# A change to a kernel

A Trainium2 kernel in Tile. Each change is traced through the code before it is run; then its result is given, and at the end why.

## The inputs

From the reference program:

~~~python
D_MODEL = 1024
BATCH = 1
SEQ = 256
DEPTH = 1
DEC_BATCH = 1
DEC_SEQ = 512
PAST_LEN = 128
HEAD_DIM = 64
N_HEADS_A = D_MODEL // (2 * HEAD_DIM)
N_HEADS_B = D_MODEL // (2 * HEAD_DIM)
N_KV_B = 2
GQA_GROUP = N_HEADS_B // N_KV_B
WIDTH_A = N_HEADS_A * HEAD_DIM
WIDTH_B = N_HEADS_B * HEAD_DIM
MIX_WIDTH = WIDTH_A + WIDTH_B
KV_WIDTH_B = N_KV_B * HEAD_DIM
IN_COLS = 3 * WIDTH_A + WIDTH_B + 2 * KV_WIDTH_B
DILATED_BRANCHES = ((128, 1), (512, 4), (2048, 16))
WINDOW_B = 128
BLOCK_B = 128
ROPE_THETA = 500000.0
ROPE_DIM = HEAD_DIM // 4
D_FF = 4 * D_MODEL
EPS = 1e-6
NEG_BIG = -1e30
kernel_name = "hymba_dilated_swa_encoder"
_drawn_inputs = setup_inputs
def setup_inputs(seed: int = 0) -> dict:
    key = jax.random.key(seed)
    ks = jax.random.split(key, 16)
    f32 = jnp.float32
    def gain(k, n):
        return 1.0 + 0.01 * jax.random.normal(k, (DEPTH, n), f32)
    return {
        "x_prompt": jax.random.normal(ks[0], (BATCH, SEQ, D_MODEL), f32),
        "x_sample": jax.random.normal(ks[1], (DEC_BATCH, DEC_SEQ, D_MODEL), f32),
        "norm_attn": gain(ks[2], D_MODEL),
        "w_in": jax.random.normal(ks[3], (DEPTH, D_MODEL, IN_COLS), f32) * D_MODEL ** -0.5,
        "q_norm_a": gain(ks[4], HEAD_DIM),
        "k_norm_a": gain(ks[5], HEAD_DIM),
        "q_norm_b": gain(ks[6], HEAD_DIM),
        "k_norm_b": gain(ks[7], HEAD_DIM),
        "sink_b": 0.5 * jax.random.normal(ks[8], (DEPTH, N_HEADS_B), f32),
        "out_norm_a": gain(ks[9], WIDTH_A),
        "out_norm_b": gain(ks[10], WIDTH_B),
        "w_o": jax.random.normal(ks[11], (DEPTH, MIX_WIDTH, D_MODEL), f32) * MIX_WIDTH ** -0.5,
        "norm_mlp": gain(ks[12], D_MODEL),
        "w_up": jax.random.normal(ks[13], (DEPTH, D_MODEL, D_FF), f32) * D_MODEL ** -0.5,
        "w_down": jax.random.normal(ks[14], (DEPTH, D_FF, D_MODEL), f32) * D_FF ** -0.5,
    }
def setup_inputs(seed=0):
    import zlib
    import numpy as np
    out = dict(_drawn_inputs(seed))
    spreads = {}
    factors = {'norm_attn': 4.259,
     'q_norm_a': 8.0,
     'k_norm_a': 8.0,
     'q_norm_b': 8.0,
     'k_norm_b': 8.0,
     'sink_b': 8.0,
     'out_norm_a': 8.0,
     'out_norm_b': 8.0,
     'norm_mlp': 7.547}
    for name, (base, spread) in spreads.items():
        noise = np.random.default_rng([zlib.crc32(name.encode()), seed]).standard_normal(out[name].shape)
        drawn = base * np.exp(spread * noise) if base else spread * noise
        out[name] = __import__('jax').numpy.asarray(drawn.astype(out[name].dtype))
    for name, factor in factors.items():
        out[name] = (out[name] * factor).astype(out[name].dtype)
    return out
~~~

## The kernel

This version passes the check below. Parts that the changes do not touch are left out, as marked.

~~~python
from contextlib import ExitStack
import concourse.bass as bass
import concourse.tile as tile
from concourse import mybir
from concourse._compat import with_exitstack
from concourse.masks import make_identity
F32 = mybir.dt.float32
F32R = mybir.dt.float32r
AF = mybir.ActivationFunctionType
ALU = mybir.AluOpType
AX = mybir.AxisListType
P = 128
D = 1024
HD = 64
NF = 32
FC = 4
EPS = 1e-6
# ... lines 18 to 24 stand in the diff
    sb = ctx.enter_context(tc.tile_pool(name="sb", bufs=1))
    ps = ctx.enter_context(tc.tile_pool(name="ps", bufs=1, space=bass.MemoryType.PSUM))
    def heap(shape, dt, name):
        return sb.tile(shape, dt, tag="heap", name=name, bufs=NHEAP)
    def acc(name):
        return ps.tile([P, 512], F32, tag="acc", name=name, bufs=4)
    def att(name):
        return ps.tile([P, 512], F32, tag="att", name=name, bufs=4)
    ident = sb.tile([P, P], F32, name="ident")
    make_identity(nc, ident)
# ... lines 35 to 47 stand in the diff
    def load_w(src, shape, name):
        with tc.high_priority(offset=600):
            raw = sb.tile(shape, F32, tag="raw", name=name + "r", bufs=3)
            hi = sb.tile(shape, F32R, tag="whi", name=name + "h", bufs=NW)
            lo = sb.tile(shape, F32R, tag="wlo", name=name + "l", bufs=NW)
# ... lines 53 to 68 stand in the diff
        nc.tensor.matmul(out, xh, wl, start=False, stop=False)
        nc.tensor.matmul(out, xl, wh, start=False, stop=stop)
    junk_n = [0]
    def junk(w=512):
# ... lines 73 to 79 stand in the diff
    def load_x(b):
        b.xT = []
        per = 1024 // b.n
        for u in range(8 // per):
# ... lines 84 to 123 stand in the diff
        sq = junk()[:, :w]
        nc.scalar.activation(sq, pt[:, :w], AF.Square, scale=rxt)
        sm = sb.tile([P, 3, 8], F32, tag="sm3", name=name + "s", bufs=4)
        nc.vector.reduce_sum(sm[:, 0, :nh], sq.rearrange("p (h d) -> p h d", d=HD), axis=AX.X)
        rsqrt_mean(sm[:, 2, :nh], sm[:, 0, :nh], HD, sm[:, 1, :nh])
        nc.gpsimd.tensor_scalar(sm[:, 0, :nh], sm[:, 2, :nh], rxt, None, op0=ALU.mult)
        qn = sb.tile([P, 8, HD], F32, tag="t2", name=name, bufs=NT2)
        nc.vector.tensor_mul(qn[:, :nh], pt[:, :w].rearrange("p (h d) -> p h d", d=HD),
                             sm[:, 0, :nh, None].to_broadcast([P, nh, HD]))
        return qn
    def rope(t, qn, parts, name):
        tmp = sb.tile([P, 2, 8, 16], F32, tag="rp", name=name, bufs=2)
        for h0, nh, g in parts:
            hs = slice(h0, h0 + nh)
            for i, tab in ((0, T1), (1, T2)):
                nc.gpsimd.tensor_tensor(tmp[:, i, hs], qn[:, hs, 0:16],
                                        tab[:, t, g, None, :].to_broadcast([P, nh, 16]), op=ALU.mult)
        h0, h1 = parts[0][0], parts[-1][0] + parts[-1][1]
        hs = slice(h0, h1)
        nc.gpsimd.tensor_sub(qn[:, hs, 0:8], tmp[:, 0, hs, 0:8], tmp[:, 1, hs, 8:16])
        nc.gpsimd.tensor_add(qn[:, hs, 8:16], tmp[:, 0, hs, 8:16], tmp[:, 1, hs, 0:8])
    def to_T(qn, npair, name):
        pt = att(name)
        for i in range(npair):
            nc.tensor.transpose(pt[:, i * P:(i + 1) * P],
                                qn[:, 2 * i:2 * i + 2].rearrange("p h d -> p (h d)"), ident)
        return pt
    def gained(hi, lo, src, g):
        nc.scalar.activation(hi, src, AF.Copy, scale=gv[:, g:g + 1])
        nc.vector.scalar_tensor_tensor(lo, src, gv[:, g:g + 1], hi.bitcast(F32),
                                       op0=ALU.mult, op1=ALU.subtract)
    def hilo(b, name):
        if b is P_:
            t = heap([P, 2, 2, b.n], F32R, name)
            return t[:, 0], t[:, 1]
        return [heap([P, 2, b.n], F32R, name + x) for x in "hl"]
    def evac_qkA(b, half):
        q = hilo(b, f"qA{b.nm}{half}")
        k = hilo(b, f"kA{b.nm}{half}")
# ... lines 163 to 172 stand in the diff
        def evac(t, pt):
            rxt = rx[:, b.t0 + t:b.t0 + t + 1]
            if tag is None:
                vt = heap([P, nh, 2, HD], F32R, f"{name}{t}")
            else:
                vt = sb.tile([P, nh, 2, HD], F32R, tag=tag, name=f"{name}{t}", bufs=4)
            v.append(vt)
            src = pt.rearrange("p (h d) -> p h d", d=HD)
            nc.scalar.activation(vt[:, :, 0], src, AF.Copy, scale=rxt)
            nc.vector.scalar_tensor_tensor(vt[:, :, 1], src, rxt, vt[:, :, 0].bitcast(F32),
                                           op0=ALU.mult, op1=ALU.subtract)
        return v, evac
    def evac_qB(b):
        q = [hilo(b, f"qB{b.nm}{i}") for i in range(2)]
# ... lines 187 to 196 stand in the diff
        k = (kk[:, 0], kk[:, 1])
        v, ev = evac_v(b, f"vB{b.nm}", 2, "vB")
# ... lines 199 to 282 stand in the diff
        if grp == 1:
            e = sb.tile([P, 4, 8], F32, tag="sink", name=f"e{b.nm}", bufs=1)
            nc.vector.tensor_sub(e[:, :b.nt], NM[:, ts, hs],
                                 nsink[:, None, :].to_broadcast([P, b.nt, 8]))
            nc.scalar.activation(e[:, :b.nt], e[:, :b.nt], AF.Exp)
            nc.vector.tensor_add(LS[:, ts, hs], LS[:, ts, hs], e[:, :b.nt])
        nc.vector.reciprocal(LS[:, ts, hs], LS[:, ts, hs])
        sm = sb.tile([P, 3, 4], F32, tag="smo", name=f"smo{b.nm}{grp}", bufs=2)
        for t in range(b.nt):
            o = b.o[grp][:, t]
            o3 = o.rearrange("p (h d) -> p h d", d=HD)
            nc.vector.tensor_mul(o3, o3, LS[:, b.t0 + t, hs, None].to_broadcast([P, 8, HD]))
            nc.scalar.activation(junk(), o, AF.Square, accum_out=sm[:, 0, t:t + 1])
# ... lines 296 to 308 stand in the diff
            h = sb.tile([P, b.nt, 512], F32, tag="o" + b.nm, name=f"h{b.nm}{n}", bufs=2)
            nc.sync.dma_start(
# ... lines 311 to 323 stand in the diff
        per = 1024 // b.n
        b.hn = [[heap([P, per, b.n], F32R, f"hn{b.nm}{u}{x}") for x in "hl"] for u in range(8 // per)]
        sm = sb.tile([P, 4, 4], F32, tag="smh", name=f"smh{b.nm}", bufs=2)
        for t in range(b.nt):
            for n in range(2):
# ... lines 329 to 383 stand in the diff
            hi = heap([P, D], F32R, f"wd{f}h")
            lo = heap([P, D], F32R, f"wd{f}l")
# ... lines 386 to 397 stand in the diff
    T1 = sb.tile([P, 4, 4, 16], F32, name="T1")
    T2 = sb.tile([P, 4, 4, 16], F32, name="T2")
    MA = sb.tile([P, 896], F32, name="MA")
    MB = sb.tile([P, 384], F32, name="MB")
    nsink = sb.tile([P, 8], F32, name="nsink")
    NM = sb.tile([P, 6, 16], F32, name="NM")
# ... lines 404 to 461 stand in the diff
    f = np.float32
    c = np.ascontiguousarray
    xs, xp = np.asarray(x_sample)[0], np.asarray(x_prompt)[0]
    w = np.asarray(w_in)[0]
    ar = {"x": np.concatenate([xs, xp], 0)}
    ar["xTs"] = c(xs.T.reshape(4, 2, P, 512).transpose(0, 2, 1, 3))
    ar["xTp"] = c(xp.T.reshape(2, 4, P, 256).transpose(0, 2, 1, 3))
    qa, ka, va = w[:, 0:512], w[:, 512:1024], w[:, 1024:1536]
    qb, kb, vb = w[:, 1536:2048], w[:, 2048:2176], w[:, 2176:2304]
    qb = qb.reshape(D, 2, 4, HD).transpose(0, 2, 1, 3).reshape(D, 512)
    cols = [np.concatenate([qa[:, :256], ka[:, :256]], 1), va,
            np.concatenate([qa[:, 256:], ka[:, 256:]], 1), qb]
    for i, m in enumerate(cols):
        ar[f"w_in{i}"] = c(m.reshape(4, 2, P, 512).transpose(0, 2, 1, 3))
    ar["w_in4"] = c(np.concatenate([kb, vb], 1).reshape(2, 4, P, 256).transpose(0, 2, 1, 3))
    ar["w_o"] = c(np.asarray(w_o)[0].reshape(4, 2, P, 2, 512).transpose(3, 0, 2, 1, 4))
    ar["w_up"] = c(np.asarray(w_up)[0].reshape(8, P, NF, P).transpose(2, 1, 0, 3))
    ar["w_down"] = c(np.asarray(w_down)[0])
    ar["gat"] = c(np.asarray(norm_attn)[0].reshape(8, P).T)
    ar["gqk"] = np.stack([np.asarray(g)[0] for g in (q_norm_a, k_norm_a, q_norm_b, k_norm_b)])
    ar["go"] = np.concatenate([np.asarray(out_norm_a)[0], np.asarray(out_norm_b)[0]])[None]
    ar["gm"] = np.asarray(norm_mlp)
    ar["sink"] = np.asarray(sink_b)
    inv = f(500000.0) ** (-np.arange(8, dtype=f) * f(2.0) / f(16))
    ang = np.arange(512, dtype=f)[:, None] * inv[None, :]
    cs = np.stack([np.cos(ang), np.sin(ang)]).astype(f)
    ar["rope"] = c(np.concatenate([cs, cs], -1).reshape(2, 4, P, 16).transpose(2, 0, 1, 3))
    d = np.arange(896)[None, :] - 384 - np.arange(P)[:, None]
    ad = np.abs(d)
    n = (ad <= 64) + 1 * ((d % 4 == 0) & (ad <= 256)) + 1 * (d % 16 == 0)
    ar["mA"] = np.where(n > 0, -np.log(np.maximum(n, 1)), BIG).astype(f)
    d = np.arange(384)[None, :] - P - np.arange(P)[:, None]
    ar["mB"] = np.where(np.abs(d) <= 128, 0.0, BIG).astype(f)
    return ar
def kernel(**inputs):
    import numpy as np
    import concourse.bacc as bacc
    from concourse.bass_utils import run_bass_kernel_spmd
    nc = bacc.Bacc("TRN2", target_bir_lowering=False, num_devices=1)
    arrays = _layouts(**inputs)
    aps = {n: nc.dram_tensor(n, v.shape, mybir.dt.from_np(v.dtype), kind="ExternalInput").ap()
           for n, v in arrays.items()}
    for n, s in (("yp", 256), ("ys", 512)):
        aps[n] = nc.dram_tensor(n, (s, D), F32, kind="ExternalOutput").ap()
    with tile.TileContext(nc) as tc:
# ... lines 507 to 509 left out
~~~

## The check

Each version is built for the chip and then run in the instruction-level simulator with its race detector on. The run must end, and the outputs must be finite and agree with the reference within bounds. A version can fail by a data race, a semaphore race, a deadlock, NaN or inf, wrong values, a read of memory that it has not written, or a refusal by the build. The simulator fills memory that was never written with NaN and refuses most reads of bytes that still belong to an earlier tile. Tile gives a tile its slot at its first write; tiles of one tag take their slots in the order in which the code first writes them, while other ready work may be reordered; a deadlock over slots is found when the kernel is built. The race detector takes semaphore waits and drains, with what follows from them, as order. Queue order serves between TensorE's matmuls and transposes, except in the row-tile case below; on another engine it does not order a compute instruction's write after an earlier compute instruction's read, whatever the distance. It also counts as data races, when nothing orders them, two engines on one PSUM bank and 32-partition quadrant, reads included; two matmuls from different row tiles of one tiling mode into one bank and quadrant; and two Pool instructions in which different Q7 cores both read or both write the same 16 partitions, the cores being counted from each operand's start partition. A wait on an engine's compute instruction covers its earlier compute instructions. Most reads of SBUF or PSUM bytes last written under another tensor's name are refused, padding included.

## Change 1, to the kernel above

~~~diff
--- before.py
+++ after.py
@@ -18,7 +18,11 @@
 BIG = 1e30
 NHEAP = 28
 NW = 3
-NT2 = 8
+NPR = 4
+LAT = 8.0
+MM, TR = 0.216, 0.109
+RATIO = 1.4, 1.4, 0.65, 1.1
+NT2 = 4
 @with_exitstack
 def tile_encoder(ctx: ExitStack, tc: tile.TileContext, a):
     nc = tc.nc
@@ -35,13 +39,43 @@
     mhalf = sb.tile([P, 8], F32, name="mhalf")
     nc.gpsimd.memset(mhalf, -0.5)
     rx = sb.tile([P, 6], F32, name="rx")
-    sx = sb.tile([P, 6], F32, name="sx")
+    ones = sb.tile([P, 1], F32, name="ones")
+    nc.gpsimd.memset(ones, 1.0)
     gat = sb.tile([P, 8], F32, name="gat")
     nc.sync.dma_start(gat, a["gat"])
     def rsqrt_mean(out, ss, n, tmp):
         w = ss.shape[-1]
         nc.vector.tensor_scalar(tmp, ss, 1.0 / n, EPS, op0=ALU.mult, op1=ALU.add)
         nc.gpsimd.tensor_tensor(out, tmp, mhalf[:, :w], op=ALU.pow)
+    clk = [0.0]
+    later = []
+    def tick(c):
+        clk[0] += c
+        while later and later[0][0] <= clk[0]:
+            later.pop(0)[1]()
+    def defer(dt, f):
+        later.append((clk[0] + dt, f))
+    def flush():
+        while later:
+            later.pop(0)[1]()
+    def run(s):
+        for c in s:
+            tick(c)
+    def pace(main, fill, ratio):
+        f = 0.0
+        for c in main:
+            tick(c)
+            f += c * ratio
+            while f > 0:
+                d = next(fill, 0)
+                if not d:
+                    break
+                tick(d)
+                f -= d
+    def until(fill, done):
+        while not done():
+            c = next(fill)
+            tick(c if c else 1.0)
     def split(raw, hi, lo):
         nc.scalar.activation(hi, raw, AF.Copy)
         nc.vector.tensor_sub(lo, raw, hi.bitcast(F32))
@@ -53,16 +87,25 @@
             nc.sync.dma_start(raw, src)
             split(raw, hi, lo)
         return hi, lo
-    def load_xT(src, k0, nk, n, name):
+    def load_xT(b, u, nk, n):
+        name = f"xT{b.nm}{u}"
         raw = sb.tile([P, nk, n], F32, tag="raw", name=name + "r", bufs=3)
         hi = heap([P, nk, n], F32R, name + "h")
         lo = heap([P, nk, n], F32R, name + "l")
-        nc.sync.dma_start(raw, src)
+        nc.sync.dma_start(raw, a["xT" + b.nm][u])
         for j in range(nk):
-            g = gat[:, k0 + j:k0 + j + 1]
+            k = u * nk + j
+            g = gat[:, k:k + 1]
             nc.scalar.activation(hi[:, j], raw[:, j], AF.Copy, scale=g)
             nc.vector.scalar_tensor_tensor(lo[:, j], raw[:, j], g, hi[:, j].bitcast(F32),
                                            op0=ALU.mult, op1=ALU.subtract)
+        if u == 0:
+            b.xq = sb.tile([P, nk, n], F32, tag="xq", name=name + "q", bufs=2)
+            nc.scalar.activation(b.xq, raw, AF.Square)
+        else:
+            sq = sb.tile([P, nk, n], F32, tag="xq", name=name + "q", bufs=2)
+            nc.scalar.activation(sq, raw, AF.Square)
+            nc.gpsimd.tensor_add(b.xq, b.xq, sq)
         return hi, lo
     def mm3(out, xh, xl, wh, wl, start, stop):
         nc.tensor.matmul(out, xh, wh, start=start, stop=False)
@@ -73,7 +116,8 @@
         junk_n[0] += 1
         return sb.tile([P, w], F32, tag="t2", name=f"junk{junk_n[0]}", bufs=NT2)
     class Batch:
-        pass
+        def __init__(self):
+            self.done = set()
     S_, P_ = Batch(), Batch()
     S_.n, S_.t0, S_.nt, S_.nm = 512, 0, 4, "s"
     P_.n, P_.t0, P_.nt, P_.nm = 256, 4, 2, "p"
@@ -84,40 +128,48 @@
             b.xT.append(None)
     def xT_unit(b, u):
         per = 1024 // b.n
-        src = a["xT" + b.nm][u]
-        b.xT[u] = load_xT(src, u * per, per, b.n, f"xT{b.nm}{u}")
+        b.xT[u] = load_xT(b, u, per, b.n)
     def xT_slice(b, k, t):
         per = 1024 // b.n
         h, l = b.xT[k // per]
         j = k % per
         return h[:, j, t * P:(t + 1) * P], l[:, j, t * P:(t + 1) * P]
     def x_stats(b):
+        per = 1024 // b.n
+        pt = att(f"xs{b.nm}")
         for t in range(b.nt):
-            raw = sb.tile([P, D], F32, tag="raw", name=f"xn{b.nm}{t}", bufs=3)
-            nc.sync.dma_start(raw, a["x"][(b.t0 + t) * P:(b.t0 + t + 1) * P, :])
-            nc.scalar.activation(raw, raw, AF.Square, accum_out=sx[:, b.t0 + t:b.t0 + t + 1])
-        s = slice(b.t0, b.t0 + b.nt)
-        tmp = sb.tile([P, 6], F32, tag="sm", name=f"rxt{b.nm}", bufs=4)
-        rsqrt_mean(rx[:, s], sx[:, s], D, tmp[:, :b.nt])
+            for j in range(per):
+                nc.tensor.matmul(pt[:, t:t + 1], b.xq[:, j, t * P:(t + 1) * P], ones,
+                                 start=(t == 0 and j == 0), stop=(t == b.nt - 1 and j == per - 1),
+                                 skip_group_check=True)
+        tmp = sb.tile([P, 4], F32, tag="sm", name=f"rxt{b.nm}", bufs=2)
+        nc.vector.tensor_scalar(tmp[:, :b.nt], pt[:, :b.nt], 1.0 / D, EPS, op0=ALU.mult, op1=ALU.add)
+        nc.gpsimd.tensor_tensor(rx[:, b.t0:b.t0 + b.nt], tmp[:, :b.nt], mhalf[:, :b.nt], op=ALU.pow)
     def project(b, c, width, evac, first=False):
         nk = 1024 // width
-        pts = [acc(f"pj{b.nm}{c}_{t}") for t in range(b.nt)]
+        per = 1024 // b.n
+        pts = None
         for u in range(8 // nk):
             if first:
-                per = 1024 // b.n
                 for v in range(u * nk // per, ((u + 1) * nk - 1) // per + 1):
                     if b.xT[v] is None:
                         xT_unit(b, v)
             wh, wl = load_w(a[f"w_in{c}"][u], [P, nk, width], f"wi{b.nm}{c}_{u}")
-            if first and u == 3:
-                x_stats(b)
+            if pts is None:
+                pts = [acc(f"pj{b.nm}{c}_{t}") for t in range(b.nt)]
             for t in range(b.nt):
                 for j in range(nk):
                     k = u * nk + j
                     xh, xl = xT_slice(b, k, t)
                     mm3(pts[t][:, :width], xh, xl, wh[:, j], wl[:, j], k == 0, k == 7)
+                yield 3 * nk * MM * width / 512
+        if first:
+            x_stats(b)
         for t in range(b.nt):
-            evac(t, pts[t])
+            f = evac(t, pts[t])
+            if f:
+                defer(LAT + 2 * t, f)
+        b.done.add(c)
     def head_norm(b, t, pt, nh, name):
         rxt = rx[:, b.t0 + t:b.t0 + t + 1]
         w = nh * HD
@@ -163,10 +215,12 @@
         def evac(t, pt):
             qn = head_norm(b, t, pt, 8, f"qn{b.nm}{half}_{t}")
             rope(t, qn, ((0, 4, 0), (4, 4, 1)), f"rp{b.nm}{half}_{t}")
-            pT = to_T(qn, 4, f"qT{b.nm}{half}_{t}").rearrange("p (i n) -> p i n", i=4)
-            ts = slice(t * P, (t + 1) * P)
-            gained(q[0][:, :, ts], q[1][:, :, ts], pT[:, 0:2], 0)
-            gained(k[0][:, :, ts], k[1][:, :, ts], pT[:, 2:4], 1)
+            def rest():
+                pT = to_T(qn, 4, f"qT{b.nm}{half}_{t}").rearrange("p (i n) -> p i n", i=4)
+                ts = slice(t * P, (t + 1) * P)
+                gained(q[0][:, :, ts], q[1][:, :, ts], pT[:, 0:2], 0)
+                gained(k[0][:, :, ts], k[1][:, :, ts], pT[:, 2:4], 1)
+            return rest
         return q, k, evac
     def evac_v(b, name, nh, tag):
         v = []
@@ -187,10 +241,12 @@
         def evac(t, pt):
             qn = head_norm(b, t, pt, 8, f"qnB{b.nm}_{t}")
             rope(t, qn, ((0, 8, 2),), f"rpB{b.nm}_{t}")
-            pT = to_T(qn, 4, f"qTB{b.nm}_{t}").rearrange("p (i n) -> p i n", i=4)
-            ts = slice(t * P, (t + 1) * P)
-            for i in range(2):
-                gained(q[i][0][:, :, ts], q[i][1][:, :, ts], pT[:, 2 * i:2 * i + 2], 2)
+            def rest():
+                pT = to_T(qn, 4, f"qTB{b.nm}_{t}").rearrange("p (i n) -> p i n", i=4)
+                ts = slice(t * P, (t + 1) * P)
+                for i in range(2):
+                    gained(q[i][0][:, :, ts], q[i][1][:, :, ts], pT[:, 2 * i:2 * i + 2], 2)
+            return rest
         return q, evac
     def evac_kvB(b):
         kk = heap([P, 2, b.n], F32R, f"kB{b.nm}")
@@ -199,84 +255,144 @@
         def evac(t, pt):
             qn = head_norm(b, t, pt, 2, f"knB{b.nm}_{t}")
             rope(t, qn, ((0, 2, 3),), f"rkB{b.nm}_{t}")
-            pT = to_T(qn, 1, f"kTB{b.nm}_{t}")
-            ts = slice(t * P, (t + 1) * P)
-            gained(k[0][:, ts], k[1][:, ts], pT[:, 0:P], 3)
             ev(t, pt[:, P:2 * P])
+            def rest():
+                pT = to_T(qn, 1, f"kTB{b.nm}_{t}")
+                ts = slice(t * P, (t + 1) * P)
+                gained(k[0][:, ts], k[1][:, ts], pT[:, 0:P], 3)
+            return rest
         return k, v, evac
-    def attend(b, pair, q, k, v, heads, kt, mask, col, sink):
-        nm = f"{b.nm}{pair}"
-        for g in range(b.nt // 2):
-            qts = (2 * g, 2 * g + 1)
-            lo_k = min(kt(qt)[0] for qt in qts)
-            hi_k = max(kt(qt)[1] for qt in qts)
-            PT = [[heap_pt(f"PT{nm}_{g}{j}{x}") for x in "hl"] for j in range(2)]
-            for qt in qts:
-                k0, k1 = kt(qt)
-                w = (k1 - k0) * P
-                sc = [att(f"sc{nm}_{qt}{j}") for j in range(2)]
-                for x, y in ((0, 0), (0, 1), (1, 0)):
-                    for j in range(2):
-                        pr = slice(j * HD, (j + 1) * HD)
-                        nc.tensor.matmul(sc[j][:, :w], q[x][pr, qt * P:(qt + 1) * P],
-                                         k[y][pr, k0 * P:k1 * P], start=(x + y == 0), stop=(x == 1))
+    def attend(b, groups):
+        small = b is P_
+        steps = [(G, i) for G in groups for i in range(2)]
+        state = {}
+        def scores(G, i):
+            nm, q, k, v, heads, g, kt, mask, col, sink = G
+            qt = 2 * g + i
+            k0, k1 = kt(qt)
+            w = (k1 - k0) * P
+            sc = [att(f"sc{nm}_{qt}{j}") for j in range(2)]
+            for x, y in ((0, 0), (0, 1), (1, 0)):
                 for j in range(2):
-                    h = heads[j]
-                    tt = sb.tile([P, 512], F32, tag="t2", name=f"pr{nm}_{qt}{j}", bufs=NT2)
-                    nm_ap = NM[:, b.t0 + qt, h:h + 1]
-                    nc.vector.tensor_tensor_reduce(
-                        tt[:, :w], sc[j][:, :w], mask(qt, k0, w), scale=1.0,
-                        scalar=BIG if sink is None else sink[:, h - 8:h - 7],
-                        op0=ALU.add, op1=ALU.min, accum_out=nm_ap)
-                    nc.scalar.activation(tt[:, :w], tt[:, :w], AF.Exp, bias=nm_ap, scale=-1.0,
-                                         accum_out=LS[:, b.t0 + qt, h:h + 1])
+                    pr = slice(j * HD, (j + 1) * HD)
+                    nc.tensor.matmul(sc[j][:, :w], q[x][pr, qt * P:(qt + 1) * P],
+                                     k[y][pr, k0 * P:k1 * P], start=(x + y == 0), stop=(x == 1))
+            tts = []
+            for j in range(2):
+                h = heads[j]
+                tt = sb.tile([P, 512], F32, tag="prob", name=f"pr{nm}_{qt}{j}", bufs=NPR)
+                nm_ap = NM[:, b.t0 + qt, h:h + 1]
+                nc.vector.tensor_tensor_reduce(
+                    tt[:, :w], sc[j][:, :w], mask(qt, k0, w), scale=1.0,
+                    scalar=BIG if sink is None else sink[:, h - 8:h - 7],
+                    op0=ALU.add, op1=ALU.min, accum_out=nm_ap)
+                nc.scalar.activation(tt[:, :w], tt[:, :w], AF.Exp, bias=nm_ap, scale=-1.0,
+                                     accum_out=LS[:, b.t0 + qt, h:h + 1])
+                tts.append(tt)
+            state[id(G), i] = tts
+            return 6 * MM * w / 512
+        def probs_T(G, i):
+            nm, q, k, v, heads, g, kt, mask, col, sink = G
+            qt = 2 * g + i
+            k0, k1 = kt(qt)
+            w = (k1 - k0) * P
+            lo_k = min(kt(2 * g)[0], kt(2 * g + 1)[0])
+            if i == 0:
+                if small:
+                    both = [heap([P, 2, 2, 256], F32R, f"PT{nm}_{g}{x}") for x in "hl"]
+                    PT = [[x[:, j] for x in both] for j in range(2)]
+                else:
+                    both = None
+                    PT = [[heap([P, 4, 256], F32R, f"PT{nm}_{g}{j}{x}") for x in "hl"] for j in range(2)]
+                state[id(G)] = PT, both
+            PT, both = state[id(G)]
+            tts = state[id(G), i]
+            qs = slice(i * P, (i + 1) * P)
+            ks = slice(k0 - lo_k, k1 - lo_k)
+            if small:
+                pt = att(f"pt{nm}_{qt}")
+                for j in range(2):
+                    for kb in range(2):
+                        nc.tensor.transpose(pt[:, (2 * j + kb) * P:(2 * j + kb + 1) * P],
+                                            tts[j][:, kb * P:(kb + 1) * P], ident)
+                src = pt.rearrange("p (i n) -> p i n", n=P)
+                hi, lo = (x.rearrange("p j k q -> p (j k) q")[:, :, qs] for x in both)
+                nc.scalar.activation(hi, src, AF.Copy)
+                nc.vector.tensor_sub(lo, src, hi.bitcast(F32))
+            else:
+                for j in range(2):
                     pt = att(f"pt{nm}_{qt}{j}")
-                    for i in range(k1 - k0):
-                        nc.tensor.transpose(pt[:, i * P:(i + 1) * P], tt[:, i * P:(i + 1) * P], ident)
+                    for n in range(k1 - k0):
+                        nc.tensor.transpose(pt[:, n * P:(n + 1) * P], tts[j][:, n * P:(n + 1) * P], ident)
                     src = pt[:, :w].rearrange("p (i n) -> p i n", n=P)
-                    qs = slice((qt - qts[0]) * P, (qt - qts[0] + 1) * P)
-                    ks = slice(k0 - lo_k, k1 - lo_k)
                     nc.scalar.activation(PT[j][0][:, ks, qs], src, AF.Copy)
                     nc.vector.tensor_sub(PT[j][1][:, ks, qs], src, PT[j][0][:, ks, qs].bitcast(F32))
+            return 2 * (k1 - k0) * TR
+        def values(G):
+            nm, q, k, v, heads, g, kt, mask, col, sink = G
+            PT, _ = state[id(G)]
+            lo_k = min(kt(2 * g)[0], kt(2 * g + 1)[0])
+            hi_k = max(kt(2 * g)[1], kt(2 * g + 1)[1])
             po = att(f"po{nm}_{g}")
             first = True
             for j in range(2):
                 for kb in range(lo_k, hi_k):
-                    use = [qt for qt in qts if kt(qt)[0] <= kb < kt(qt)[1]]
-                    q0, q1 = (use[0] - qts[0]) * P, (use[-1] - qts[0] + 1) * P
+                    use = [i for i in range(2) if kt(2 * g + i)[0] <= kb < kt(2 * g + i)[1]]
+                    q0, q1 = use[0] * P, (use[-1] + 1) * P
                     for x in range(2):
                         nc.tensor.matmul(po[:, 256 * j + q0:256 * j + q1], v(kb, j),
                                          PT[j][x][:, kb - lo_k, q0:q1], start=first,
                                          stop=(j == 1 and kb == hi_k - 1 and x == 1),
                                          skip_group_check=True)
                         first = False
-            oT = sb.tile([P, 512], F32, tag="t2", name=f"oT{nm}_{g}", bufs=NT2)
+            oT = sb.tile([P, 512], F32, tag="oT", name=f"oT{nm}_{g}", bufs=2)
             nc.scalar.activation(oT, po, AF.Copy)
+            state[id(G), "o"] = oT
+            return 4 * (hi_k - lo_k) * TR
+        def outs(G):
+            nm, q, k, v, heads, g, kt, mask, col, sink = G
+            oT = state[id(G), "o"]
             pb = att(f"pb{nm}_{g}")
             for i in range(4):
                 nc.tensor.transpose(pb[:, i * P:(i + 1) * P], oT[:, i * P:(i + 1) * P], ident)
             for j in range(2):
                 hc = col(heads[j])
                 nc.vector.reduce_sum(
-                    b.o[heads[j] // 8][:, qts[0]:qts[0] + 2, hc * HD:(hc + 1) * HD],
+                    b.o[heads[j] // 8][:, 2 * g:2 * g + 2, hc * HD:(hc + 1) * HD],
                     pb[:, 256 * j:256 * j + 256].rearrange("p (t x d) -> p t d x", t=2, x=2), axis=AX.X)
-    def heap_pt(name):
-        return heap([P, 4, 256], F32R, name)
-    def attend_A(b, half, q, k, v):
+            return 4 * TR
+        yield scores(*steps[0])
+        for n, (G, i) in enumerate(steps):
+            c = 0
+            if n + 1 < len(steps):
+                c += scores(*steps[n + 1])
+                yield c
+                c = 0
+            c += probs_T(G, i)
+            if i == 0 and n >= 2:
+                c += values(steps[n - 1][0])
+            if i == 1 and n >= 3:
+                c += outs(steps[n - 2][0])
+            yield c
+        yield values(groups[-1])
+        yield outs(groups[-1])
+    def groups_A(b, half, q, k, v):
         for pr in range(2):
             h0 = 4 * half + 2 * pr
-            attend(b, f"A{h0}", (q[0][:, pr], q[1][:, pr]), (k[0][:, pr], k[1][:, pr]),
-                   lambda kb, j, h0=h0: v[kb][:, h0 + j].rearrange("p x d -> p (x d)"),
-                   (h0, h0 + 1), lambda qt: (0, b.nt),
-                   lambda qt, k0, w: MA[:, 384 - P * qt:384 - P * qt + w], lambda h: h, None)
-    def attend_B(b, q, k, v):
+            for g in range(b.nt // 2):
+                yield (f"{b.nm}A{h0}", (q[0][:, pr], q[1][:, pr]), (k[0][:, pr], k[1][:, pr]),
+                       lambda kb, j, h0=h0: v[kb][:, h0 + j].rearrange("p x d -> p (x d)"),
+                       (h0, h0 + 1), g, lambda qt: (0, b.nt),
+                       lambda qt, k0, w: MA[:, 384 - P * qt:384 - P * qt + w], lambda h: h, None)
+    def groups_B(b, q, k, v):
         for pr in range(4):
             qq = q[pr // 2]
-            attend(b, f"B{pr}", (qq[0][:, pr % 2], qq[1][:, pr % 2]), k,
-                   lambda kb, j: v[kb][:, j].rearrange("p x d -> p (x d)"),
-                   (8 + pr, 12 + pr), lambda qt: (max(0, qt - 1), min(b.nt, qt + 2)),
-                   lambda qt, k0, w: MB[:, (k0 - qt + 1) * P:(k0 - qt + 1) * P + w],
-                   lambda h: h - 8, nsink)
+            for g in range(b.nt // 2):
+                yield (f"{b.nm}B{pr}", (qq[0][:, pr % 2], qq[1][:, pr % 2]), k,
+                       lambda kb, j: v[kb][:, j].rearrange("p x d -> p (x d)"),
+                       (8 + pr, 12 + pr), g, lambda qt: (max(0, qt - 1), min(b.nt, qt + 2)),
+                       lambda qt, k0, w: MB[:, (k0 - qt + 1) * P:(k0 - qt + 1) * P + w],
+                       lambda h: h - 8, nsink)
     def mix_norm(b, grp):
         ts = slice(b.t0, b.t0 + b.nt)
         hs = slice(8 * grp, 8 * grp + 8)
@@ -296,13 +412,16 @@
             rsqrt_mean(sm[:, 2, t:t + 1], sm[:, 0, t:t + 1], 512, sm[:, 1, t:t + 1])
             nc.vector.scalar_tensor_tensor(o, o, sm[:, 2, t:t + 1], go[:, 512 * grp:512 * grp + 512],
                                            op0=ALU.mult, op1=ALU.mult)
-            pt = att(f"mx{b.nm}{grp}{t}")
-            for i in range(4):
-                nc.tensor.transpose(pt[:, i * P:(i + 1) * P], o[:, i * P:(i + 1) * P], ident)
-            src = pt.rearrange("p (i n) -> p i n", n=P)
-            ks = slice(4 * grp, 4 * grp + 4)
-            nc.scalar.activation(b.mx[t][0][:, ks], src, AF.Copy)
-            nc.vector.tensor_sub(b.mx[t][1][:, ks], src, b.mx[t][0][:, ks].bitcast(F32))
+    def mix_T(b, grp, t):
+        o = b.o[grp][:, t]
+        m = heap([P, 2, 4, P], F32R, f"mx{b.nm}{grp}{t}")
+        b.mx[t, grp] = m
+        pt = att(f"mx{b.nm}{grp}{t}")
+        for i in range(4):
+            nc.tensor.transpose(pt[:, i * P:(i + 1) * P], o[:, i * P:(i + 1) * P], ident)
+        src = pt.rearrange("p (i n) -> p i n", n=P)
+        nc.scalar.activation(m[:, 0], src, AF.Copy)
+        nc.vector.tensor_sub(m[:, 1], src, m[:, 0].bitcast(F32))
     def out_proj(b):
         b.h = []
         for n in range(2):
@@ -311,13 +430,17 @@
                 h, a["x"][b.t0 * P:(b.t0 + b.nt) * P, n * 512:(n + 1) * 512].rearrange("(t p) d -> p t d", p=P))
             b.h.append(h)
         for n in range(2):
-            pts = [acc(f"wo{b.nm}{n}_{t}") for t in range(b.nt)]
+            pts = None
             for u in range(4):
                 wh, wl = load_w(a["w_o"][n, u], [P, 2, 512], f"wo{b.nm}{n}_{u}")
+                if pts is None:
+                    pts = [acc(f"wo{b.nm}{n}_{t}") for t in range(b.nt)]
                 for t in range(b.nt):
                     for j in range(2):
                         k = 2 * u + j
-                        mm3(pts[t], b.mx[t][0][:, k], b.mx[t][1][:, k], wh[:, j], wl[:, j], k == 0, k == 7)
+                        m = b.mx[t, k // 4]
+                        mm3(pts[t], m[:, 0, k % 4], m[:, 1, k % 4], wh[:, j], wl[:, j], k == 0, k == 7)
+                    yield 6 * MM
             for t in range(b.nt):
                 nc.vector.tensor_add(b.h[n][:, t], b.h[n][:, t], pts[t])
     def mlp_norm(b):
@@ -329,55 +452,73 @@
                 nc.scalar.activation(junk(), b.h[n][:, t], AF.Square, accum_out=sm[:, n, t:t + 1])
             nc.gpsimd.tensor_add(sm[:, 2, t:t + 1], sm[:, 0, t:t + 1], sm[:, 1, t:t + 1])
             rsqrt_mean(sm[:, 2, t:t + 1], sm[:, 2, t:t + 1], D, sm[:, 3, t:t + 1])
-            ts = slice(t * P, (t + 1) * P)
             for n in range(2):
                 hs = sb.tile([P, 512], F32, tag="t2", name=f"hs{b.nm}{t}{n}", bufs=NT2)
                 nc.vector.scalar_tensor_tensor(hs, b.h[n][:, t], sm[:, 2, t:t + 1],
                                                gm[:, 512 * n:512 * n + 512], op0=ALU.mult, op1=ALU.mult)
-                pt = att(f"hT{b.nm}{t}{n}")
-                for i in range(4):
-                    nc.tensor.transpose(pt[:, i * P:(i + 1) * P], hs[:, i * P:(i + 1) * P], ident)
-                for c in range(4 // per):
-                    src = pt[:, c * per * P:(c + 1) * per * P].rearrange("p (i n) -> p i n", n=P)
-                    hi, lo = b.hn[n * 4 // per + c]
-                    nc.scalar.activation(hi[:, :, ts], src, AF.Copy)
-                    nc.vector.tensor_sub(lo[:, :, ts], src, hi[:, :, ts].bitcast(F32))
-    def mlp():
-        for c in range(NF // FC):
-            us = [[heap([P, 2, 512], F32R, f"us{c}{i}{x}") for x in "hl"] for i in range(FC // 2)]
-            up = [heap([P, FC, 256], F32R, f"up{c}{x}") for x in "hl"]
-            for i in range(FC):
-                f = c * FC + i
-                wh, wl = load_w(a["w_up"][f], [P, 8, P], f"wu{f}")
-                for b in (S_, P_):
-                    per = 1024 // b.n
-                    pt = acc(f"u{f}{b.nm}")
-                    o = pt[:, :b.n]
-                    for k in range(8):
-                        hi, lo = (x[:, k % per] for x in b.hn[k // per])
-                        nc.tensor.matmul(o, wh[:, k], hi, start=(k == 0), stop=False)
-                        nc.tensor.matmul(o, wh[:, k], lo, start=False, stop=False)
-                        nc.tensor.matmul(o, wl[:, k], hi, start=False, stop=(k == 7))
-                    r = sb.tile([P, 512], F32, tag="t2", name=f"r{f}{b.nm}", bufs=NT2)[:, :b.n]
-                    r2 = sb.tile([P, 512], F32, tag="t2", name=f"q{f}{b.nm}", bufs=NT2)[:, :b.n]
-                    uh, ul = (us[i // 2][x][:, i % 2] if b is S_ else up[x][:, i] for x in range(2))
-                    nc.scalar.activation(r, o, AF.Relu)
-                    nc.scalar.activation(uh, r, AF.Square)
-                    nc.vector.tensor_mul(r2, r, r)
-                    nc.vector.tensor_sub(ul, r2, uh.bitcast(F32))
-            wd = [load_wd(c * FC + i) for i in range(FC)]
-            for b in (S_, P_):
-                for t in range(b.nt):
-                    ts = slice(t * P, (t + 1) * P)
-                    for n in range(2):
-                        pt = acc(f"y{c}{b.nm}{t}{n}")
-                        ns = slice(n * 512, (n + 1) * 512)
-                        for i in range(FC):
-                            uh, ul = (us[i // 2][x][:, i % 2, ts] if b is S_ else up[x][:, i, ts] for x in range(2))
-                            mm3(pt, uh, ul, wd[i][0][:, ns], wd[i][1][:, ns], i == 0, i == FC - 1)
-                        nc.vector.tensor_add(b.h[n][:, t], b.h[n][:, t], pt)
-                        if c == NF // FC - 1:
-                            nc.sync.dma_start(a["y" + b.nm][t * P:(t + 1) * P, ns], b.h[n][:, t])
+                defer(LAT + t, lambda t=t, n=n, hs=hs: mlp_T(b, t, n, hs))
+    def mlp_T(b, t, n, hs):
+        per = 1024 // b.n
+        ts = slice(t * P, (t + 1) * P)
+        pt = att(f"hT{b.nm}{t}{n}")
+        for i in range(4):
+            nc.tensor.transpose(pt[:, i * P:(i + 1) * P], hs[:, i * P:(i + 1) * P], ident)
+        for c in range(4 // per):
+            src = pt[:, c * per * P:(c + 1) * per * P].rearrange("p (i n) -> p i n", n=P)
+            hi, lo = b.hn[n * 4 // per + c]
+            nc.scalar.activation(hi[:, :, ts], src, AF.Copy)
+            nc.vector.tensor_sub(lo[:, :, ts], src, hi[:, :, ts].bitcast(F32))
+    def up(b, f, w, u):
+        per = 1024 // b.n
+        wh, wl = w
+        pt = acc(f"u{f}{b.nm}")
+        o = pt[:, :b.n]
+        for k in range(8):
+            hi, lo = (x[:, k % per] for x in b.hn[k // per])
+            nc.tensor.matmul(o, wh[:, k], hi, start=(k == 0), stop=False)
+            nc.tensor.matmul(o, wh[:, k], lo, start=False, stop=False)
+            nc.tensor.matmul(o, wl[:, k], hi, start=False, stop=(k == 7))
+        r = sb.tile([P, 512], F32, tag="prob", name=f"r{f}{b.nm}", bufs=NPR)[:, :b.n]
+        r2 = sb.tile([P, 512], F32, tag="t2", name=f"q{f}{b.nm}", bufs=NT2)[:, :b.n]
+        nc.scalar.activation(r, o, AF.Relu)
+        nc.scalar.activation(u[0], r, AF.Square)
+        nc.vector.tensor_mul(r2, r, r)
+        nc.vector.tensor_sub(u[1], r2, u[0].bitcast(F32))
+        return 24 * MM * b.n / 512
+    def chunk_tiles(c):
+        us = [[heap([P, 2, 512], F32R, f"us{c}{i}{x}") for x in "hl"] for i in range(FC // 2)]
+        up = [heap([P, FC, 256], F32R, f"up{c}{x}") for x in "hl"]
+        return {S_: [[us[i // 2][x][:, i % 2] for x in range(2)] for i in range(FC)],
+                P_: [[up[x][:, i] for x in range(2)] for i in range(FC)]}
+    def mlp_up(c, u, bs, ws=None):
+        for i in range(FC):
+            f = c * FC + i
+            w = ws[i] if ws else load_w(a["w_up"][f], [P, 8, P], f"wu{f}")
+            for b in bs:
+                yield up(b, f, w, u[b][i])
+    def mlp_down(c, u):
+        wd = [load_wd(c * FC + i) for i in range(FC)]
+        for b in (S_, P_):
+            for t in range(b.nt):
+                ts = slice(t * P, (t + 1) * P)
+                for n in range(2):
+                    pt = acc(f"y{c}{b.nm}{t}{n}")
+                    ns = slice(n * 512, (n + 1) * 512)
+                    for i in range(FC):
+                        uh, ul = (x[:, ts] for x in u[b][i])
+                        mm3(pt, uh, ul, wd[i][0][:, ns], wd[i][1][:, ns], i == 0, i == FC - 1)
+                    nc.vector.tensor_add(b.h[n][:, t], b.h[n][:, t], pt)
+                    if c == NF // FC - 1:
+                        nc.sync.dma_start(a["y" + b.nm][t * P:(t + 1) * P, ns], b.h[n][:, t])
+                    yield 3 * FC * MM
+    def load_wh(f):
+        with tc.high_priority(offset=300):
+            raw = sb.tile([P, 8, P], F32, tag="raw", name=f"wu{f}r", bufs=3)
+            hi = heap([P, 8, P], F32R, f"wu{f}h")
+            lo = heap([P, 8, P], F32R, f"wu{f}l")
+            nc.sync.dma_start(raw, a["w_up"][f])
+            split(raw, hi, lo)
+        return hi, lo
     def load_wd(f):
         with tc.high_priority(offset=300):
             raw = sb.tile([P, D], F32, tag="raw", name=f"wd{f}r", bufs=3)
@@ -386,12 +527,6 @@
             nc.sync.dma_start(raw, a["w_down"][f * P:(f + 1) * P, :])
             split(raw, hi, lo)
         return hi, lo
-    def start_batch(b):
-        load_x(b)
-        b.q0, b.k0, ev0 = evac_qkA(b, 0)
-        b.vA, evv = evac_v(b, f"vA{b.nm}", 8, None)
-        return ev0, evv
-    ev0, evv = start_batch(S_)
     gv = sb.tile([P, 4], F32, name="gv")
     gb = sb.tile([P, 4, 16], F32, name="gb")
     cc = sb.tile([P, 2, 4, 16], F32, name="cc")
@@ -404,58 +539,100 @@
     LS = sb.tile([P, 6, 16], F32, name="LS")
     def tables():
         for j in range(2):
-            nc.gpsimd.dma_start(gv[j * HD:(j + 1) * HD], a["gqk"].rearrange("g d -> d g"))
+            nc.sync.dma_start(gv[j * HD:(j + 1) * HD], a["gqk"].rearrange("g d -> d g"))
         for j in range(2):
             nc.gpsimd.memset(gv[j * HD:j * HD + 16], 1.0)
         for g in (0, 2):
             nc.vector.tensor_scalar(gv[:, g:g + 1], gv[:, g:g + 1], -(HD ** -0.5), None, op0=ALU.mult)
-        nc.gpsimd.dma_start(gb, a["gqk"][None, :, 0:16].to_broadcast([P, 4, 16]))
-        nc.gpsimd.dma_start(cc, a["rope"])
+        nc.sync.dma_start(gb, a["gqk"][None, :, 0:16].to_broadcast([P, 4, 16]))
+        nc.sync.dma_start(cc, a["rope"])
         for i, T in ((0, T1), (1, T2)):
             for t in range(4):
                 nc.vector.tensor_mul(T[:, t], gb, cc[:, i, t, None, :].to_broadcast([P, 4, 16]))
-        nc.gpsimd.dma_start(MA, a["mA"])
-        nc.gpsimd.dma_start(MB, a["mB"])
-        nc.gpsimd.dma_start(nsink, a["sink"].to_broadcast([P, 8]))
+        nc.sync.dma_start(MA, a["mA"])
+        nc.sync.dma_start(MB, a["mB"])
+        nc.sync.dma_start(nsink, a["sink"].to_broadcast([P, 8]))
         nc.vector.tensor_scalar(nsink, nsink, -1.0, None, op0=ALU.mult)
-    tables()
-    def qkv(b, ev0, evv, then):
+    def qkv(b):
+        b.xT = [None] * (b.n * 8 // 1024)
         b.o = [sb.tile([P, b.nt, 512], F32, tag="o" + b.nm, name=f"o{b.nm}{i}", bufs=2) for i in range(2)]
-        project(b, 0, 512, ev0, first=True)
-        project(b, 1, 512, evv)
-        then(0)
-        b.q1, b.k1, ev1 = evac_qkA(b, 1)
-        project(b, 2, 512, ev1)
-        then(1)
-        b.qB, evq = evac_qB(b)
-        project(b, 3, 512, evq)
-        b.kB, b.vB, evk = evac_kvB(b)
-        project(b, 4, 256, evk)
-        then(2)
-    def attention(b, i):
-        if i == 2:
-            attend_B(b, b.qB, b.kB, b.vB)
-        else:
-            attend_A(b, i, *((b.q1, b.k1) if i else (b.q0, b.k0)), b.vA)
-    def mix(b):
-        b.mx = [[heap([P, 8, P], F32R, f"mx{b.nm}{t}{x}") for x in "hl"] for t in range(b.nt)]
-        mix_norm(b, 0)
-        mix_norm(b, 1)
+        b.mx = {}
+        q0, k0, ev0 = evac_qkA(b, 0)
+        yield from project(b, 0, 512, ev0, first=True)
+        if b is S_:
+            tables()
+        b.vA, evv = evac_v(b, f"vA{b.nm}", 8, None)
+        yield from project(b, 1, 512, evv)
+        b.A0 = list(groups_A(b, 0, q0, k0, b.vA))
+        q1, k1, ev1 = evac_qkA(b, 1)
+        yield from project(b, 2, 512, ev1)
+        b.A1 = list(groups_A(b, 1, q1, k1, b.vA))
+        qB, evq = evac_qB(b)
+        yield from project(b, 3, 512, evq)
+        kB, vB, evk = evac_kvB(b)
+        yield from project(b, 4, 256, evk)
+        b.B = list(groups_B(b, qB, kB, vB))
+    def wait():
+        mark = later[-1] if later else None
+        while mark is not None and mark in later:
+            yield 0
+    def fills():
+        yield from qkv(S_)
+        yield from qkv(P_)
+    fill = fills()
+    until(fill, lambda: 1 in S_.done)
+    flush()
+    pace(attend(S_, S_.A0), fill, RATIO[0])
+    until(fill, lambda: 2 in S_.done)
+    flush()
+    pace(attend(S_, S_.A1), fill, RATIO[1])
+    until(fill, lambda: 4 in S_.done)
+    flush()
     go = heap([P, D], F32, "go")
-    nc.gpsimd.dma_start(go, a["go"].to_broadcast([P, D]))
-    qkv(S_, ev0, evv, lambda i: attention(S_, i))
-    qkv(P_, *start_batch(P_), lambda i: None)
-    mix(S_)
-    for i in range(3):
-        attention(P_, i)
-    mix(P_)
-    out_proj(S_)
-    gm = heap([P, D], F32, "gm")
-    nc.gpsimd.dma_start(gm, a["gm"].to_broadcast([P, D]))
-    mlp_norm(S_)
-    out_proj(P_)
+    nc.sync.dma_start(go, a["go"].to_broadcast([P, D]))
+    mix_norm(S_, 0)
+    pace(attend(S_, S_.B), fill, RATIO[2])
+    until(fill, lambda: 4 in P_.done)
+    mix_norm(S_, 1)
+    for grp in range(2):
+        for t in range(4):
+            defer(LAT * grp + 2 * t, lambda grp=grp, t=t: mix_T(S_, grp, t))
+    gm = sb.tile([P, D], F32, name="gm")
+    def fills2():
+        yield from wait()
+        yield from out_proj(S_)
+        nc.sync.dma_start(gm, a["gm"].to_broadcast([P, D]))
+        mlp_norm(S_)
+        yield from wait()
+        yield from mlp_up(0, u0, (S_,), w0)
+    fill = fills2()
+    pace(attend(P_, P_.A0), fill, RATIO[3])
+    pace(attend(P_, P_.A1), fill, RATIO[3])
+    mix_norm(P_, 0)
+    pace(attend(P_, P_.B), fill, RATIO[3])
+    mix_norm(P_, 1)
+    for grp in range(2):
+        for t in range(2):
+            defer(LAT * grp + 2 * t, lambda grp=grp, t=t: mix_T(P_, grp, t))
+    w0 = [load_wh(f) for f in range(FC)]
+    u0 = chunk_tiles(0)
+    n = 0
+    for c in fill:
+        tick(c if c else 1.0)
+        n += c
+        if c and not later:
+            break
+    run(out_proj(P_))
     mlp_norm(P_)
-    mlp()
+    for c in fill:
+        tick(c if c else 1.0)
+    flush()
+    run(mlp_up(0, u0, (P_,), w0))
+    run(mlp_down(0, u0))
+    for c in range(1, NF // FC):
+        u = chunk_tiles(c)
+        run(mlp_up(c, u, (S_, P_)))
+        run(mlp_down(c, u))
 def _layouts(x_prompt, x_sample, norm_attn, w_in, q_norm_a, k_norm_a, q_norm_b, k_norm_b,
              sink_b, out_norm_a, out_norm_b, w_o, norm_mlp, w_up, w_down):
     import numpy as np
~~~

### Trace

1. Hunks in order.
 - Constants: NPR=4, LAT, MM, TR and RATIO are new; NT2 goes 8→4, NHEAP stays 28.
 - `sx` goes, `ones` comes; a host clock (`tick`, `defer`, `pace`, `until`) orders the emission.
 - `load_xT` adds tag `xq` (2×[P,nk,n]). `x_stats` becomes fp32 matmuls into an `att` bank.
 - `project` becomes a generator, and `evac` returns deferred transposes.
 - `attend` is pipelined, with tags `prob` (4) and `oT` (2).
 - `mix_T` takes one heap tile per (t, grp). `out_proj` and the MLP become generators.
 - `load_wh` takes heap tiles; `gm` leaves the heap for its own tile.
 - `nc.gpsimd.dma_start` becomes `nc.sync.dma_start`; the driver is rewritten.

2. `x_stats`. `b.xq[:, j, t*P:(t+1)*P]` is [128,128] and `ones` is [128,1], so column t receives the token sums. Does one `start` at t=0, j=0 serve four columns? It clears the bank's bits, and columns 1 to 3 then find clear bits and overwrite. That is the first idiom which the Trainium skill's PSUM page allows. `ones` is written by `nc.gpsimd.memset(ones, 1.0)`. Pool reads `tmp` and `mhalf`, which are in SBUF, so PSUM stays off Pool.

3. `xq` slots. S holds `b.xq` and one `sq` at a time; P's two `xq` tiles together also need the slot of S's `b.xq`, which is freed by S's `x_stats`, emitted earlier. Two slots suffice.

4. Heap during S's A0: xT 8, vA 4, q0/k0 4, q1/k1 4, PT 8 = 28. Could qB make it 32? A0's main total is 26.06; ×1.4 = 36.5, which is 29 yields of 1.296. `until` had already taken one, so 30 of the 32 yields of projects 2 and 3 are used. qB comes after A0. In A1: xT 8 + vA 4 + q1/k1 4 + qB 4 + PT 8 = 28, and kB follows the last xT read. It closes at exactly 28.

5. Can `next(fill)` in `until` run off the end? P has 36 yields, 19 of them used in A1, so 17 remain = 22.03. S's B phase totals 35.63; ×0.65 = 23.16, and `next(fill, 0)` in `pace` exhausts the generator first. `4 in P_.done` holds on arrival.

6. SBUF, in bytes per partition.
 - heap 28×4096 = 114688; raw 12288; whi + wlo 24576: 151552.
 - t2 8192, xq 8192, prob 8192, oT 4096, gm 4096: 184320.
 - os 16384, op 8192: 208896. vB 4096, rp 2048: 215040.
 - T1 + T2 2048, MA 3584, MB 1536: 222208.
 - ident, cc, gb, NM, LS, sm3 and the small tiles are about 3072: 225280, or 220 KiB.

 The same sum before the change: t2 is 16384 and xq, prob, oT and gm are absent, giving about 208960 (204 KiB).

7. Which limit applies? The Trainium skill's SBUF page gives 224 KiB active less 16 KiB of DMA-descriptor scratch, about 208 KiB usable (212992 bytes). The old sum fits with 4 KiB to spare; the new one is 12288 bytes over. Could the scratch be gone, since no `nc.gpsimd.dma_start` remains? The `bacc.Bacc("TRN2", target_bir_lowering=False, num_devices=1)` line is unchanged, and nothing printed gives the scratch back. `NT2 = 4` saves 8192, which `prob` takes back; xq, oT and gm are net growth of 16384. All tags belong to pool `sb`, open for the whole kernel, so their slots add up. The suspicion stands.

8. Emission of `out_proj(S_)`, in case space were granted. `wait()` marks the last mix_T, due 14 after the defers. P's A0 and A1 cost 6.95 each, 13.90 together, and draw only zeros. B costs 13.90; ×1.1 = 15.3, so 12 yields of `out_proj(S_)` are drawn out of 32.

9. The loop `if c and not later: break` follows. mix_T of P is due at 0, 2, 8 and 10; eight ticks of 1.296 reach 10.37. The break therefore comes at yield 20. Yields 1 to 16 are n=0; 17 to 20 are n=1, u=0, t=0..3. All four `wos1_t` tiles have had their first write and fill tag `acc` (bufs=4).

10. `run(out_proj(P_))` is emitted next and needs `wop0_0` in tag `acc`. Can S's remaining matmuls overtake it? They need the weights `wos1_1`, whose first writes in `whi` come after P's eight loads. Three `whi` slots hold P's first three loads, which only P's matmuls release, and those wait for `acc`. This is a slot cycle, so a second fault is present.

11. Remaining places. `u0` and `w0` are bound before `mlp_up` is reached, since at the break `fills2` is still inside `out_proj`. P's `PT` through `both` is [P,2,2,256], 4096 bytes, within the heap slot. `gm` is loaded before `mlp_norm(S_)` reads it. `mix_T` reads `o` after `mix_norm` has written it. Nothing further there.

12. Weighing. Both faults are met while building, on every schedule. The pool's 220 KiB against about 208 KiB usable is a refusal for space and stands ahead of the ordering of slots; the `acc`/`whi` cycle is what would show if the space were granted. The forecast is a refusal by the build for lack of SBUF, with a slot deadlock as the runner-up.

Verdict before the run: the build refuses it (chance of passing: 14 in 100).

### Result

The version was refused by the build.

~~~text
ValueError: Not enough space for pool "sb" with 220 kb per partition, max_allocated=0 in MemoryType.SB. There was 207.8740234375 kb per partition left
  Pool allocated at kernel.py:29
  line 684, in kernel: tile_encoder(tc, aps)
~~~

## Trying a fix

Steps 6 and 7: pool `sb` asks 220 kb, 207.874 remain; `xq`, `gm` and `rp` must yield 13 KiB. Step 10's `acc`/`whi` cycle needs `out_proj(S_)` finished first. Hidden besides: project 0's `rope` reads `T1`, `T2` before `tables()` writes them.

~~~diff
--- before.py
+++ after.py
@@ -101,8 +101,8 @@
                                            op0=ALU.mult, op1=ALU.subtract)
         if u == 0:
-            b.xq = sb.tile([P, nk, n], F32, tag="xq", name=name + "q", bufs=2)
+            b.xq = sb.tile([P, nk, n], F32, tag="op", name=name + "q", bufs=2)
             nc.scalar.activation(b.xq, raw, AF.Square)
         else:
-            sq = sb.tile([P, nk, n], F32, tag="xq", name=name + "q", bufs=2)
+            sq = sb.tile([P, nk, n], F32, tag="op", name=name + "q", bufs=2)
             nc.scalar.activation(sq, raw, AF.Square)
             nc.gpsimd.tensor_add(b.xq, b.xq, sq)
@@ -165,4 +165,6 @@
                 yield 3 * nk * MM * width / 512
         if first:
+            if b is S_:
+                tables()
             x_stats(b)
         for t in range(b.nt):
@@ -185,5 +187,5 @@
         return qn
     def rope(t, qn, parts, name):
-        tmp = sb.tile([P, 2, 8, 16], F32, tag="rp", name=name, bufs=2)
+        tmp = sb.tile([P, 2, 8, 16], F32, tag="rp", name=name, bufs=1)
         for h0, nh, g in parts:
             hs = slice(h0, h0 + nh)
@@ -560,6 +562,4 @@
         q0, k0, ev0 = evac_qkA(b, 0)
         yield from project(b, 0, 512, ev0, first=True)
-        if b is S_:
-            tables()
         b.vA, evv = evac_v(b, f"vA{b.nm}", 8, None)
         yield from project(b, 1, 512, evv)
@@ -598,8 +598,9 @@
         for t in range(4):
             defer(LAT * grp + 2 * t, lambda grp=grp, t=t: mix_T(S_, grp, t))
-    gm = sb.tile([P, D], F32, name="gm")
+    gm = heap([P, D], F32, "gm")
     def fills2():
         yield from wait()
         yield from out_proj(S_)
+        S_.done.add("o")
         nc.sync.dma_start(gm, a["gm"].to_broadcast([P, D]))
         mlp_norm(S_)
@@ -621,5 +622,5 @@
         tick(c if c else 1.0)
         n += c
-        if c and not later:
+        if "o" in S_.done and len(P_.mx) == 4:
             break
     run(out_proj(P_))
~~~

Tag `op` has two 4096-byte slots, idle until P's attention, so `xq` costs nothing; `gm` in the heap saves 4096 and one `rp` slot 1024, giving 207 KiB. S's four accumulators are drained before P's. The heap stays at 28 slots and `gm` arrives when out_proj tiles are leaving. The remaining risk is a slot cycle in `heap` or `t2`, now only four deep; passing is likelier than not. Chance of passing: 66 in 100.

The patched version passed the check.

The run confirms that the patched version builds and passes in the simulator; it was not run on a chip. It cures the fault, though no run tested alone the `rp`, `tables()` or loop hunks. It gives up the second `rp` slot, returns `gm` to the heap, and draws all of `out_proj(S_)` before `out_proj(P_)`. "must yield 13 KiB" is rounded up: 220 less 207.874 is about 12.13 KiB. `xq` and `gm` yield 12 of it, so the `rp` slot is needed too, and 895 bytes stay free.

## Why change 1 failed

The rule is that every tag keeps its slots while the pool is open, so, where no tile is placed with `offset=`, an SBUF pool's size is the sum over its tags of slots times the bytes of the largest tile, padded to a multiple of 32, and the build refuses a sum above what is left. It is the limit of the SBUF that step 7 takes from the Trainium skill. Before the change `gm` shared the heap's slots, and no "xq", "prob" or "oT" slots stood beside `NT2 = 8`.

On a chip. The build refuses this version, so no program exists and nothing reaches a chip.

The trace in hindsight. Steps 6 and 7 decided it, and they hold. The message puts the limit at 212863 bytes, close to step 7's rounded 212992, which makes the excess 12417 rather than 12288. It also settles step 7's doubt: the scratch space was not given back. Counted tile by tile, each padded to a multiple of 32 bytes, the small tiles of step 6 come to exactly 3072.

Step 11's "Nothing further there" is false. At the end of `project(b, 0, 512, ev0, first=True)` each `evac` calls `rope`, which reads `T1` and `T2`, while `tables()` is emitted only afterwards in `qkv`. The patched version emits `tables()` ahead of `x_stats(b)`. No run showed this fault.

The `acc`/`whi` cycle of steps 8 to 10 was not run either. Its counts hold: 12 yields, then 8 more, 20 of 32. The patched version lacks that cycle: its loop breaks on `"o" in S_.done and len(P_.mx) == 4`, so `out_proj(S_)` is finished before `run(out_proj(P_))`.

To carry over. When a change adds pool tags, slots or bytes, or moves a tile out of a shared tag, add up slots times bytes for every tag of the SBUF pools open together, and set the total against the usable SBUF (about 208 KiB per partition), not the 224 KiB active.
